# A change to a kernel

A Trainium2 kernel in raw Bass. Each change is traced through the code before it is run; then its result is given, and at the end why.

## The inputs

From the reference program:

~~~python
D_MODEL = 1024
BATCH = 1
SEQ = 512
DEPTH = 1
DEC_BATCH = 8
DEC_SEQ = 8
PAST_LEN = 4096
PAGE_SIZE = 128
N_META = 16
D_LRU = 1024
LRU_BLOCKS = 16
LRU_BW = D_LRU // LRU_BLOCKS
LRU_CONV = 4
LRU_C = 8.0
ML_HEADS = 4
D_ML = 1024
ML_DH = D_ML // ML_HEADS
MLSTM_CHUNK = 64
D_FF = 2816
FFN_CONV = 3
N_IN = D_LRU + 4 * D_ML + 2 * ML_HEADS + 2 * D_MODEL
EPS = 1e-6
kernel_name = "hawk_mlstm_parallel_gated_convffn_step"
~~~

The reference program's inputs, by name, type and shape:

~~~text
x_prompt: float32 [1, 512, 1024]
x_sample: float32 [8, 8, 1024]
state_lru_conv: float32 [1, 8, 3, 1024]
state_lru_h: float32 [1, 8, 1024]
state_mlstm_C: float32 [1, 8, 4, 256, 256]
state_mlstm_n: float32 [1, 8, 4, 256]
state_mlstm_m: float32 [1, 8, 4]
state_ffn_conv: float32 [1, 8, 2, 5632]
meta_tokens: float32 [16, 1024]
norm1_g: float32 [1, 1024]
w_in: float32 [1, 1024, 7176]
b_in: float32 [1, 7176]
lru_conv_w: float32 [1, 4, 1024]
lru_conv_b: float32 [1, 1024]
lru_w_r: float32 [1, 16, 64, 64]
lru_b_r: float32 [1, 1024]
lru_w_i: float32 [1, 16, 64, 64]
lru_b_i: float32 [1, 1024]
lru_lambda: float32 [1, 1024]
mlstm_head_g: float32 [1, 1024]
w_branch_a: float32 [1, 1024, 1024]
w_branch_b: float32 [1, 1024, 1024]
w_out: float32 [1, 1024, 1024]
norm2_g: float32 [1, 1024]
w_up: float32 [1, 1024, 5632]
ffn_conv_w: float32 [1, 3, 5632]
ffn_conv_b: float32 [1, 5632]
w_down: float32 [1, 2816, 1024]
final_g: float32 [1024]
~~~

## The kernel

This version passes the check below. Parts that the changes do not touch are left out, as marked.

~~~python
import numpy as np
import concourse.bass as bass
from concourse import mybir
from contextlib import ExitStack
F32 = mybir.dt.float32
F32R = mybir.dt.float32r
ALU = mybir.AluOpType
ACT = mybir.ActivationFunctionType
ds = bass.ds
D = 1024
P = 128
KT = D // P
SEQ, META = 512, 16
TP = SEQ + META
NB, LS = 8, 8
T = TP + NB * LS
HALF = T // 2
TT = -(-T // P)
LAST = T - (TT - 1) * P
TAIL = LAST - NB * LS
NS = NB + 1
HEADS, DH = 4, 256
LW, FW = 4, 3
FF = 2816
UPT = 2 * FF // P
# ... lines 26 to 32 left out
COL_F = COL_I + HEADS
COL_GA = COL_F + HEADS
COL_GB = COL_GA + D
C_N1, C_N2, C_BIN, C_BGA, C_BGB, C_CW, C_CB, C_BR, C_BI = 0, 8, 16, 56, 64, 72, 104, 112, 120
C_LAM, C_HG, C_H0 = 128, 136, 144
C_NS, C_FCB = 256, 320
C_FCW = (384, 384 + UPT, 512)
# ... lines 40 to 45 stand in the diff
B_WB = B_GB + 8
B_OUT = B_WB + 8
B_FFN = B_OUT + 8
# ... lines 49 to 57 stand in the diff
T_HEAD0 = T_WA + 8
T_PRE0 = T_HEAD0 + 8
T_HEAD = T_PRE0 + 5
# ... lines 61 to 66 left out
FC = -(-UPT // KT)
TB = 4 * T
SLOT = 4 * HK * P
class Chain:
    def __init__(self, eng, sem):
        self.eng, self.sem, self.base, self.n = eng, sem, 0, 0
    def __call__(self, ins):
        ins.then_inc(self.sem, 1)
        self.n += 1
        return ins
    def wait(self):
        self.eng.wait_ge(self.sem, self.base + self.n)
    def link(self, ins):
        self(ins)
        self.wait()
    def loop(self, first, last, per, body):
        start = self.n
        with self.eng.Fori(first, last) as i:
            self.base = start + per * (i - first)
            self.n = 0
            body(i)
            assert self.n == per, (self.n, per)
        self.base, self.n = 0, start + per * (last - first)
def flat(ap):
    return ap.rearrange("p o t -> p (o t)")
def hybrid_layer(nc, a, o):
    w_in, b_in = a["w_in"][0], a["b_in"][0]
    ctx = ExitStack()
    with ctx:
        base = 16512
        def sb(name, shape, off, dt=F32):
            return nc.alloc_sbuf_tensor_at(name, shape, dt, offset=base + off)
        def sem(name):
            return ctx.enter_context(nc.semaphore(name))
# ... lines 101 to 103 left out
        o_h = o_b + 8 * TB
# ... lines 105 to 120 left out
        resid = sb("resid", [P, 8, T], o_b)
        x_tok = sb("x_tok", [P, TT, D], o_h)
        rows = sb("rows", [P, NROW, P], o_h + 20480)
# ... lines 124 to 146 left out
        hsq = sb("h_sq", [P, 2, T], r + 2048 + 5 * TB)
# ... lines 148 to 159 left out
        xsq = sb("x_sq", [P, 2, T], o_c)
        rbc = sb("rstd", [P, T], o_c + 2 * TB)
        fout = sb("f_out", [18, 2, D], o_c + 3 * TB)
        gh = sb("gh", [P, HK, T], o_h, F32R)
        gl = sb("gl", [P, HK, T], o_h + HK * TB, F32R)
        r = o_h + 2 * HK * TB
        FP = FW - 1 + T
        up = sb("up", [P, 2, FP], r)
        cv = sb("conv", [P, 2, T], r + 4768)
        r += 4768 + 2 * TB
# ... lines 170 to 177 stand in the diff
        ones = sb("ones", [P, P], r + 512)
        mask = sb("mask", [P, 2, P], r + 1024)
        sel = sb("sel", [P, HEADS, P], r + 2048)
        gq = sb("gate_rows", [P, T], r + 4096)
        r += 4096 + TB
        nst = sb("n_state", [P, NS, 8], r)
        misc = sb("misc", [P, 256], r + 288)
        bd = sb("lru_gate_w", [P, 2, P], r + 1312)
        cp = [cp0, sb("c_prompt1", [P, 2, DH], r + 1312)]
        ss, rms, eps, one = misc[:, 0:5], misc[:, 8:13], misc[:, 16:17], misc[:, 17:18]
        qb, negc = misc[:, 24:32], misc[:, 32:40]
        lam = [misc[:, 40 + 8 * n:48 + 8 * n] for n in range(6)]
        ssf, rmsf = misc[:, 96:101], misc[:, 104:109]
        gbias = misc[0:HEADS, 112:114]
        mst = misc[0:HEADS, 120:128]
        mout = misc[0:HEADS, 128:137]
        ring = ctx.enter_context(nc.psum_tensor("ring", [P, 2, 2, 512], F32))
        bank = ctx.enter_context(nc.psum_tensor("bank", [P, 4, 512], F32))
        wide = [ring[:, s].rearrange("p h t -> p (h t)") for s in range(2)]
        bx = [bank[:, 0], bank[:, 1]]
        by = bank[:, 2]
        bz = bank[:, 3]
        def rt(s, rows_=slice(0, P)):
# ... lines 201 to 206 stand in the diff
            return ap.rearrange("p o (h t) -> p (o h) t", h=2)
        w_loaded = [sem("w_loaded0"), sem("w_loaded1")]
# ... lines 209 to 215 stand in the diff
        lam_abs, lam_exp, gate_abs, gate_exp, gates_ready = (
            sem("lam_abs"), sem("lam_exp"), sem("gate_abs"), sem("gate_exp"), sem("gates_ready"))
        bd_in, negc_ready = sem("bd_in"), sem("negc_ready")
        bd_zero, conv_done, lru_ps, lru_act, lru_q, lru_sq, lru_h, lru_hi, lru_lo_ = (
            sem("bd_zero"), sem("conv_done"), sem("lru_ps"), sem("lru_act"), sem("lru_q"),
            sem("lru_sq"), sem("lru_h"), sem("lru_hi"), sem("lru_lo"))
        c_in = [sem(f"c_in{n}") for n in range(4)]
        c_out = [sem(f"c_out{n}") for n in range(4)]
        cp_out = sem("cp_out")
        arg_part = sem("arg_part")
        scores, arg_done, w_done, p_done = sem("scores"), sem("arg_done"), sem("w_done"), sem("p_done")
        qe_done, kw_done, y_done, y_evicted, z_done, z_evicted = (
            sem("qe_done"), sem("kw_done"), sem("y_done"), sem("y_evicted"), sem("z_done"),
# ... lines 229 to 246 stand in the diff
            return T_HEAD + HT * (h - 1) + 7 if h else T_PRE0
        def fill_tile(h, n):
            return T_HEAD + HT * h + (n if n < 7 else 8 if h + 1 == HEADS else 12)
# ... lines 250 to 253 left out
        def _(sp):
# ... lines 255 to 269 left out
            def load_x(dst, sems):
                sp.dma_start(dst[0:META, 0], meta).then_inc(sems[0], 16)
                sp.dma_start(dst[META:P, 0], xp[0:P - META]).then_inc(sems[0], 16)
                for i in range(1, TT - 1):
                    sp.dma_start(dst[:, i], xp[P * i - META:P * i - META + P]).then_inc(sems[i], 16)
                sp.dma_start(dst[0:TAIL, TT - 1], xp[SEQ - TAIL:SEQ]).then_inc(sems[TT - 1], 16)
                sp.dma_start(dst[TAIL:LAST, TT - 1], xs).then_inc(sems[TT - 1], 16)
# ... lines 277 to 286 stand in the diff
                    (0, 120, aview(a["lru_b_i"][0])), (1, 0, aview(a["lru_lambda"][0])),
                    (1, 8, aview(a["mlstm_head_g"][0])),
                    (1, 16, a["state_lru_h"][0].rearrange("b (f c) -> (b f) c", c=P))))
            sp.wait_ge(gate_zero, 1)
            g0 = stage[:, 0, 0:D].rearrange("p (k m) -> p k m", m=P)
            for c0, at in ((COL_I, 0), (COL_F, 32)):
                sp.dma_start(g0[:, :, at:at + HEADS],
# ... lines 294 to 307 stand in the diff
            with nc.allow_non_contiguous_dma(reason="32 single values"):
                sp.dma_start(mst, a["state_mlstm_m"][0].rearrange("b h -> h b")).then_inc(gate_rows_in, 16)
            sp.wait_ge(w_lo, 1)
            load(2, 0, w_in, slice(P, 2 * P))
            def lru_load(p):
                for g, w in enumerate((a["lru_w_r"][0], a["lru_w_i"][0])):
                    for hf in range(2):
                        sp.dma_start(bd[BW * hf:BW * hf + BW, g, BW * hf:BW * hf + BW],
# ... lines 316 to 333 stand in the diff
            sp.dma_start(o["s_lru_conv"][0].rearrange("b j c -> (b j) c"), conv_out[3:27, :]).then_inc(lru_out, 16)
            sp.dma_start(o["p_lru_h"].rearrange("l b (f c) -> (l b f) c", c=P), h_out[0:8, :]).then_inc(lru_out, 16)
            sp.dma_start(o["s_lru_h"].rearrange("l b (f c) -> (l b f) c", c=P), h_out[8:72, :]).then_inc(lru_out, 16)
            def head_load(n):
                b = B_HEAD + n
                if n < 8 * HEADS:
                    h, part, j = n // 8, n % 8 // 2, n % 2
                    c0 = D * (1 + part) + DH * h + P * j
                else:
                    c0 = COL_GB + P * (n - 8 * HEADS)
# ... lines 344 to 358 left out
            with nc.allow_non_contiguous_dma(reason="32 single values"):
                sp.dma_start(o["s_mlstm_m"][0].rearrange("b h -> h b"), mout[:, 1:NS]).then_inc(m_out, 16)
            sp.wait_ge(tile_done, T_WA + 8)
# ... lines 362 to 394 left out
            sp.wait_ge(tile_evicted, T_NOUT + 1)
# ... lines 396 to 404 left out
            for h in range(2):
                b0 = B_FFN + B_HALF * h
# ... lines 407 to 411 left out
                if h == 0:
                    sp.wait_ge(tile_evicted, T_OUT + 8)
# ... lines 414 to 421 left out
                def fc_store(n):
                    sp.wait_ge(fc_evicted, n + 1)
# ... lines 424 to 432 left out
                else:
# ... lines 434 to 437 left out
                    for n in range(4, FC):
                        fc_store(n)
# ... lines 440 to 455 stand in the diff
            st = Chain(pool, pool_step)
            pool.memset(stage[:, 0, 0:D], 0.0).then_inc(gate_zero, 1)
            st.link(pool.memset(ident[:, :], 0.0))
            st.link(pool.memset(sel[:, :, :], 0.0))
            st.link(pool.memset(mask[:, :, :], 0.0))
            st.link(pool.memset(misc[:, :], 1.0))
            st.wait()
            st.link(pool.memset(eps, EPS))
            pool.memset(ones[:, :], 1.0).then_inc(const_done, 1)
# ... lines 465 to 473 left out
            st.wait()
            for b in range(NB):
                c0 = TAIL + LS * b
# ... lines 477 to 479 left out
            st.wait()
            pool.memset(bd[:, :, :], 0.0).then_inc(bd_zero, 1)
            pool.wait_ge(bd_zero, 1)
            st.wait()
            pool.memset(misc[:, 200:201], 0.0).then_inc(const_done, 1)
# ... lines 485 to 494 left out
            for h in range(2):
                b0 = B_FFN + B_HALF * h
# ... lines 497 to 499 left out
        def _(act):
            st = Chain(act, act_step)
            def hi(b, slot, n, t, loaded):
                act.wait_ge(w_loaded[slot], loaded)
                if t is not None:
                    act.wait_ge(tile_done, t)
                act.activation(whi[:, slot, 0:n], stage[:, slot, 0:n], ACT.Copy).then_inc(w_hi, 1)
# ... lines 507 to 510 left out
            def evict(t, out, in_, func, **kw_):
                act.wait_ge(tile_evicted, t)
                act.wait_ge(tile_done, t + 1)
                if not isinstance(t, int):
                    past()
                act.activation(out, in_, func, **kw_).then_inc(tile_evicted, 1)
            act.wait_ge(const_done, 1)
            for i in range(TT):
                n = P if i < TT - 1 else LAST
                act.wait_ge(x_in[i], 32 if i in (0, TT - 1) else 16)
                if i:
                    st.wait()
                st(act.activation(sq_tok[0:n, :], x_tok[0:n, i], ACT.Square, accum_out=ss[0:n, i:i + 1]))
                st.wait()
                act.activation(rms[0:n, i:i + 1], ss[0:n, i:i + 1], ACT.Sqrt, scale=1.0 / D,
# ... lines 526 to 541 stand in the diff
                act.activation(xh[:, f], wide[t % 2][:, 0:T], ACT.Copy, scale=cols[:, C_N1 + f:C_N1 + f + 1]
                               ).then_inc(xn_hi, 1)
            act.wait_ge(lam_abs, 1)
            act.activation(lam[0], lam[0], ACT.Exp, scale=-1.0).then_inc(lam_exp, 1)
            t = T_GATE
            act.wait_ge(gate_rows_in, 48)
            act.wait_ge(tile_done, t + 1)
            st(act.activation(h2(gs[:, 0, :]), bank[0:HEADS, 0:2, 0:HALF], ACT.Identity, bias=gbias[:, 0:1]))
            act.wait_ge(tile_evicted, t)
            act.activation(h2(gs[:, 1, :]), bank[32:32 + HEADS, 0:2, 0:HALF], ACT.Copy).then_inc(tile_evicted, 1)
            def lru_gates(p):
# ... lines 553 to 559 left out
                st.wait()
# ... lines 561 to 567 left out
            def lru_split(p):
                act.wait_ge(lru_h, p + 1)
                past()
                act.activation(flat(hh[:, ds(p, 1), :]), flat(uc[:, ds(p, 1), :]), ACT.Copy).then_inc(lru_hi, 1)
            def u_pair(i, first=False):
# ... lines 573 to 582 stand in the diff
                    lru_gates(i)
                    lru_root(i)
            def ga_pair(i):
                for j in range(2):
                    t, f = T_GA + 2 * i + j, 2 * i + j
                    hi(B_GA + f + 1, (B_GA + j + 1) % 2, D, t, 16 * i + loads_of(B_GA + j + 1))
                    if j == 0:
                        lru_gates(i + 4)
                        lru_root(i + 4)
                    else:
# ... lines 593 to 598 stand in the diff
            lru_split(3)
            st.loop(0, 4, 2, ga_pair)
            evict(T_LC, conv_out[:, :], wide[T_LC % 2][0:27, :], ACT.Copy)
            evict(T_LC + 1, h_out[:, :], wide[(T_LC + 1) % 2][0:72, 0:P], ACT.Copy)
            with act.Fori(0, 4) as i:
# ... lines 604 to 606 left out
            def project(n, t, between=None):
# ... lines 608 to 613 left out
                if n >= 8 * HEADS:
                    jj = n - 8 * HEADS
# ... lines 616 to 633 left out
            def prelude(h, t0):
# ... lines 635 to 639 left out
                for m in range(3):
                    t = t0 + 2 + m
                    w2 = wide[t % 2].rearrange("p (c w d) -> p c w d", w=2, d=DH)
                    act.wait_ge(tile_done, t + 1)
# ... lines 644 to 680 left out
            for f in range(8):
                if f == 6:
                    act.wait_ge(head_done, HEADS)
                act.activation(xh[:, f], hb[:, f], ACT.Copy).then_inc(hb_hi, 1)
            evict(T_NOUT, n_rows[:, :], wide[T_NOUT % 2][0:72, 0:P], ACT.Copy)
            def wb_pair(i, residual):
                for j in range(2):
# ... lines 688 to 691 left out
                    act.activation(flat(mh[:, ds(f, 1), :]), flat(merged[:, ds(f, 1), :]), ACT.Copy).then_inc(m_hi, 1)
# ... lines 693 to 703 left out
            def out_pair(i):
                for j in range(2):
                    b, t, f = B_OUT + 2 * i + j, T_OUT + 2 * i + j, 2 * i + j
                    hi(b + 1, (B_OUT + j + 1) % 2, D, t, 16 * i + loads_of(B_OUT + j + 1))
                    act.wait_ge(tile_evicted, t + 1)
                    past()
                    act.activation(flat(xh[:, ds(f, 1), :]), flat(resid[:, ds(f, 1), :]), ACT.Copy,
                                   scale=cols[:, ds(f + C_N2, 1)]).then_inc(x2_hi, 1)
# ... lines 712 to 718 stand in the diff
                def activate(i):
                    g = HK * h + i
                    act.wait_ge(gate_conv, g + 1)
# ... lines 722 to 725 left out
                    act.activation(flat(gh[:, ds(i, 1), :]), cv[:, 0], ACT.Copy).then_inc(g_hi, 1)
                def up_pair(i, first=False, last=False):
# ... lines 728 to 747 left out
                else:
                    for m in range(FC):
# ... lines 750 to 754 left out
                        act.activation(fout[:, m % 2, 0:w_], bank2(m % 2)[0:18, 0:w_], ACT.Copy).then_inc(fc_evicted, 1)
            for i in range(TT):
                n, t = P if i < TT - 1 else LAST, T_FIN + i
# ... lines 758 to 764 stand in the diff
                               ).then_inc(fin_rms, 1)
        @block.vector
        def _(dve):
            st = Chain(dve, dve_step)
            stt, ts, tt, cpy = dve.scalar_tensor_tensor, dve.tensor_scalar, dve.tensor_tensor, dve.tensor_copy
            def mul_add(out, in0, scalar, in1, op0=ALU.mult, op1=ALU.add):
                return stt(out=out, in0=in0, scalar=scalar, in1=in1, op0=op0, op1=op1)
            for i in range(TT):
                n = P if i < TT - 1 else LAST
# ... lines 774 to 776 left out
            dve.wait_ge(tile_evicted, T_XN)
            for f in range(8):
                dve.wait_ge(xn_hi, f + 1)
                mul_add(xl[:, f], wide[(T_XN + f) % 2][:, 0:T], cols[:, C_N1 + f:C_N1 + f + 1], xh[:, f].bitcast(F32),
# ... lines 781 to 787 stand in the diff
                st.link(tt(z, y, z2, ALU.mult))
                st.link(tt(z2, z, z, ALU.mult))
                st.link(ts(p, z2, 1.0 / (2 * LSE_TERMS + 1), None, ALU.mult))
                for m in range(LSE_TERMS - 1, 0, -1):
                    st.link(mul_add(p, p, 1.0 / (2 * m + 1), z2, ALU.add, ALU.mult))
                st.link(mul_add(p, p, 1.0, z, ALU.add, ALU.mult))
                st.link(ts(z, p, 2.0, None, ALU.mult))
            L_ = cols[:, C_LAM:C_LAM + 8]
            mul_add(lam[0], L_, -1.0, L_, ALU.mult, ALU.max).then_inc(lam_abs, 1)
            dve.wait_ge(lam_exp, 1)
            log1p_exp(*lam[0:4])
# ... lines 799 to 804 stand in the diff
                    uf, cf = u[:, ds(f, 1), :], uc[:, ds(f, 1), :]
                    w = [cols[:, ds(f + (C_CW + 8 * m), 1)] for m in range(LW)]
                    us = usamp[:, j]
                    for g in range(2):
                        hist = cols[:, C_LC[g]:C_LC[g] + 96].rearrange("p (b l f) -> p b l f", l=LW - 1, f=8)
                        st(cpy(us[:, 4 * g:4 * g + 4, 0:LW - 1],
                               hist[:, :, :, ds(f, 1)].rearrange("p b l o -> p b (l o)")))
                    st(cpy(us[:, :, LW - 1:], flat(uf)[:, LW - 1 + TP:UW].rearrange("p (b l) -> p b l", l=LS)))
# ... lines 813 to 819 left out
                    st.wait()
                    st(ts(cS, us[:, :, 0:LS], w[0], cols[:, ds(f + C_CB, 1)], ALU.mult, ALU.add))
                    for m in range(1, LW):
                        st(mul_add(cP, flat(uf)[:, m:m + TP], w[m], cP))
                        st.wait()
# ... lines 825 to 830 left out
            def first(ap):
# ... lines 832 to 834 left out
            def lru_square(p):
# ... lines 836 to 840 left out
                st.wait()
                mul_add(th[:, :], ri[:, 0], 1.0, th[:, :], ALU.add, ALU.mult).then_inc(lru_q, 1)
            def lru_scan(p):
# ... lines 844 to 850 left out
                st.wait()
                st(tt(first(i_), first(i_), r_[:, 0:NB], ALU.add))
                st(ts(first(a_), first(a_), 0.0, None, ALU.mult))
                st.wait()
# ... lines 855 to 857 left out
                st(cpy(hlast[:, :, ds(p, 1)].rearrange("p b o -> p (b o)"), flat(uc[:, ds(p, 1), TP - 1:T])[:, 0:65:LS]))
            def lru_lo(p):
                dve.wait_ge(lru_hi, p + 1)
                tt(flat(hl[:, ds(p, 1), :]), flat(uc[:, ds(p, 1), :]), flat(hh[:, ds(p, 1), :]).bitcast(F32),
                   ALU.subtract).then_inc(lru_lo_, 1)
            def u_pair(i, first_=False):
                conv(2 * i, 0)
                if first_:
# ... lines 866 to 876 stand in the diff
                lru_lo(i + 4)
            st.wait()
            u_pair(0, True)
            st.loop(1, 4, 2 * 12 + 2 + 5, u_pair)
            lru_lo(3)
            st.loop(0, 4, 2 + 5, ga_pair)
            dve.wait_ge(tile_evicted, T_WA)
            with dve.Fori(0, 4) as i:
                for j in range(2):
                    f = 2 * i + j
                    dve.wait_ge(tile_done, T_WA + f + 1)
                    m_ = merged[:, ds(f, 1), :]
                    tt(h2o(m_), rt((T_WA + j) % 2), h2o(m_), ALU.mult).then_inc(tile_evicted, 1)
            ig, f_, yy, s3, s4, s5 = (gs[:, m, :] for m in range(6))
            st.link(ts(f_, f_, gbias[:, 1:2], None, ALU.add))
            mul_add(yy, f_, -1.0, f_, ALU.mult, ALU.max).then_inc(gate_abs, 1)
# ... lines 893 to 939 left out
            for h in range(HEADS):
# ... lines 941 to 956 left out
                for c in range(TT):
                    n, L, c0 = 5 * h + c, P if c < 4 else LAST, P * c
# ... lines 959 to 976 left out
                    def update(m):
                        dve.wait_ge(z_done, kap + m + 1)
                        Z = bz if (m % 2 == 0) else bx[(n + 1) % 2]
                        if m == 0:
                            C = cpr[:, :, :].rearrange("p i v -> p (i v)")
                        else:
                            nb = NB * h + m - 1
                            C = cs[:, nb % 4].rearrange("p i v -> p (i v)")
                        if c == 0:
                            cpy(C, Z).then_inc(z_evicted, 1)
# ... lines 987 to 990 left out
                        mul_add(C, C, ebc[:, col:col + 1], Z).then_inc(z_evicted, 1)
# ... lines 992 to 1005 left out
                    if c == 0:
                        cpy(npr, by[:, 384:386]).then_inc(y_evicted, 1)
                    elif c < 4:
                        dve.wait_ge(y_evicted, n)
                        mul_add(npr, npr, ebc[:, c0 + L - 1:c0 + L], by[:, 384:386]).then_inc(y_evicted, 1)
                    else:
                        dec = ebc[:, TP - 1:T:LS].rearrange("p (b o) -> p b o", o=1)
                        nall = nst[:, :, 2 * h:2 * h + 2]
                        dve.wait_ge(y_evicted, n)
                        st.link(tt(ntmp[:, :, :], nall, dec.to_broadcast([P, NS, 2]), ALU.mult))
                        tt(nall, ntmp[:, :, :], by[:, 384:384 + 2 * NS].rearrange("p (i b) -> p b i", b=NS),
                           ALU.add).then_inc(y_evicted, 1)
                    if nu == 1:
                        update(0)
                dve.wait_ge(tile_evicted, pre + 2)
# ... lines 1021 to 1026 stand in the diff
            head_norm(HEADS - 1)
            dve.wait_ge(head_done, HEADS)
            for f in range(8):
                dve.wait_ge(hb_hi, f + 1)
                tt(xl[:, f], hb[:, f], xh[:, f].bitcast(F32), ALU.subtract).then_inc(hb_lo, 1)
            def wb_pair(i):
                for j in range(2):
                    f, t = 2 * i + j, T_WB + 2 * i + j
                    g_, m_ = gbs[:, ds(f, 1), :], merged[:, ds(f, 1), :]
                    dve.wait_ge(tile_done, t + 1)
                    dve.wait_ge(tile_evicted, t)
                    tt(h2o(g_), rt((T_WB + j) % 2), h2o(g_), ALU.mult).then_inc(tile_evicted, 1)
                    dve.wait_ge(tile_evicted, t + 1)
                    tt(flat(m_), flat(m_), flat(g_), ALU.add).then_inc(m_done, 1)
# ... lines 1041 to 1047 left out
            dve.wait_ge(tile_evicted, T_OUT)
            dve.wait_ge(res_evicted, 8)
            def out_pair(i):
                for j in range(2):
                    f, t = 2 * i + j, T_OUT + 2 * i + j
                    r_ = resid[:, ds(f, 1), :]
                    dve.wait_ge(tile_done, t + 1)
                    tt(h2o(r_), rt((T_OUT + j) % 2), h2o(r_), ALU.add).then_inc(tile_evicted, 1)
# ... lines 1056 to 1063 stand in the diff
            dve.wait_ge(rbc_done, 1)
            st.wait()
            for h in range(2):
                t0 = T_FFN + B_HALF * h
                def gated(i):
                    g = HK * h + i
                    st.wait()
                    dve.wait_ge(gelu_done, g + 1)
                    tt(cv[:, 0], cv[:, 0], cv[:, 1], ALU.mult).then_inc(prod_done, 1)
# ... lines 1073 to 1075 left out
                def up_pair(i, first=False):
                    if not first:
                        gated(i - 1)
                    for j in range(2):
# ... lines 1080 to 1082 left out
                        dve.wait_ge(tile_done, t + 1)
                        tt(h2(U[:, FW - 1:FP]), rt((t0 + j) % 2), h2(rbc[:, :]), ALU.mult).then_inc(tile_evicted, 1)
# ... lines 1085 to 1088 left out
                        dve.wait_ge(tile_evicted, t + 1)
# ... lines 1090 to 1099 left out
                        st.wait()
                        st(ts(cS, fs[:, :, 0:LS], w[0], bias, ALU.mult, ALU.add))
                        for m in range(1, FW):
                            st(mul_add(cP, U[:, m:m + TP], w[m], cP))
                            st.wait()
# ... lines 1105 to 1109 left out
                if h:
                    dve.wait_ge(tile_done, t0)
# ... lines 1112 to 1115 left out
                with dve.Fori(0, 4) as i:
                    for j in range(2):
                        t = t1 + 2 * i + j
                        r_ = resid[:, ds(2 * i + j, 1), :]
                        dve.wait_ge(tile_done, t + 1)
                        tt(h2o(r_), rt((t1 + j) % 2), h2o(r_), ALU.add).then_inc(tile_evicted, 1)
            dve.wait_ge(fg_in, 16)
            for i in range(TT):
# ... lines 1124 to 1132 stand in the diff
            def begin(t):
                if not isinstance(t, int) or t >= 2:
                    pe.wait_ge(tile_evicted, t - 1)
            def split_product(out, slot, kn, xh_, xl_, wait_k=None, ks=None):
                for kk in ks or range(kn):
                    if wait_k:
                        wait_k(kk)
                    for m, (w, x) in enumerate(((whi, xh_), (whi, xl_), (wlo, xh_))):
                        for hf in range(2):
                            last = pe.matmul(out(hf), w[:, slot, kk * P:kk * P + P], x[:, kk, HALF * hf:HALF * hf + HALF],
                                             start=kk == 0 and m == 0, stop=kk == kn - 1 and m == 2)
                return last
            def gemm(b, t, bslot, tslot, kn, xh_, xl_, wait_k=None):
                pe.wait_ge(w_lo, b + 1)
# ... lines 1147 to 1160 stand in the diff
                    n = P if i < TT - 1 else LAST
                    last = pe.transpose(dst[:, P * i:P * i + n], src[0:n, i, P * f:P * f + P], ident[0:n, 0:n])
                return last
            def gate_step(kk):
                pe.wait_ge(tile_evicted, T_XN + kk + 1)
                return split_product(lambda hf: bank[:, hf, 0:HALF], 0, KT, xh, xl, ks=[kk])
            for f in range(8):
                begin(T_XN + f)
                token_transposes(wide[(T_XN + f) % 2], f, x_tok).then_inc(tile_done, 1)
                if f == 2:
                    pe.wait_ge(w_lo, 1)
                if f >= 2:
# ... lines 1173 to 1178 stand in the diff
                if not isinstance(p, int):
                    pe.wait_ge(lru_act, 2 * p)
                for g in range(2):
                    for hf in range(2):
                        last = pe.matmul(bank[:, 2 * g + hf, 0:HALF], bd[:, g, :],
                                         flat(uc[:, ds(p, 1), HALF * hf:HALF * hf + HALF]), start=True, stop=True)
                last.then_inc(lru_ps, 1)
            def with_lru(b0, t0, i, p, at):
                for j in range(2):
                    if j == at:
                        lru_gates(p)
                    gemm(b0 + 2 * i + j, t0 + 2 * i + j, (b0 + j) % 2, (t0 + j) % 2, KT, xh, xl)
                if at == 2:
                    lru_gates(p)
            pe.wait_ge(tile_evicted, T_GATE + 1)
# ... lines 1194 to 1201 left out
            for f in range(8):
                last = pe.transpose(wide[t % 2][0:27, P * f:P * f + P], ulast[:, f, :], ident[:, :])
            last.then_inc(tile_done, 1)
            begin(t + 1)
            pe.transpose(wide[(t + 1) % 2][0:72, 0:P], stage[:, 0, D + 224:D + 224 + 72], ident[:, :]).then_inc(tile_done, 1)
# ... lines 1207 to 1211 left out
            def fill(h, n, ks=range(KT)):
# ... lines 1213 to 1216 left out
                last = split_product(lambda hf: ring[:, t % 2, hf, 0:HALF], b % 2, KT, xh, xl, ks=ks)
                if ks[-1] == KT - 1:
                    last.then_inc(tile_done, 1)
            def prelude(h, t0):
                s = h % 2
                for m, r0 in enumerate((64, 96)):
                    begin(t0 + m)
                    for hf in range(2):
                        last = pe.matmul(ring[:, (t0 + m) % 2, hf, 0:HALF], sel[r0:r0 + HEADS, h, :],
                                         gq[r0:r0 + HEADS, HALF * hf:HALF * hf + HALF], start=True, stop=True)
                    last.then_inc(tile_done, 1)
                for m in range(3):
                    t = t0 + 2 + m
                    begin(t)
                    for cc in range(2 if m < 2 else 1):
                        c = 2 * m + cc
                        L = P if c < 4 else LAST
                        for w_, src in enumerate((k[s], vf)):
                            for jj in range(2):
                                last = pe.transpose(wide[t % 2][0:L, 512 * cc + 256 * w_ + 128 * jj:][:, 0:P],
# ... lines 1237 to 1240 left out
            for h in range(HEADS):
                s, t0 = h % 2, T_HEAD + HT * h
                mixed = (5, 6) if h + 1 < HEADS else (5,)
                def score(c):
                    n, L, c0 = 5 * h + c, P if c < 4 else LAST, P * c
# ... lines 1246 to 1257 left out
                def values(c):
                    n, L, c0 = 5 * h + c, P if c < 4 else LAST, P * c
# ... lines 1260 to 1272 left out
                    first_ = L - 1 if c < 4 else TAIL - 1
                    for jj in range(2):
                        last = pe.matmul(by[:, 384 + nu * jj:384 + nu * jj + nu], kt[s][0:L, c, P * jj:P * jj + P],
                                         w[:, first_:first_ + LS * (nu - 1) + 1:LS], start=False, stop=True,
                                         skip_group_check=True)
                    def across(cols_, C, ncol=None):
                        for jj in range(2):
                            for ii in range(2):
                                last = pe.matmul(by[:, P * jj + cols_.start:P * jj + cols_.stop], C[:, ii, P * jj:P * jj + P],
                                                 qe[:, ii, c0 + cols_.start:c0 + cols_.stop], start=False, stop=ii == 1,
                                                 skip_group_check=True)
                        for ii in range(2 if ncol is not None else 0):
                            last = pe.matmul(by[:, 256 + cols_.start:256 + cols_.stop],
# ... lines 1286 to 1298 left out
                    if inter:
                        pe.wait_ge(qe_done, 3 * h + 3)
                        pe.wait_ge(z_evicted, kap)
                        last = across(slice(0, L if c < 4 else TAIL), cpr, nst[:, 0, 2 * h:2 * h + 2])
                    if c < 4:
                        last.then_inc(y_done, 1)
# ... lines 1305 to 1311 left out
                    for b in range(NB):
                        nb = NB * h + b
                        pe.wait_ge(c_in[nb % 4], 16 * (nb // 4 + 1))
                        last = across(slice(TAIL + LS * b, TAIL + LS * b + LS), cs[:, nb % 4])
                        if b == NB - 1:
                            last.then_inc(y_done, 1)
# ... lines 1318 to 1321 left out
                for c in range(TT):
                    values(c)
                    if c < 4:
                        score(c + 1)
# ... lines 1326 to 1337 stand in the diff
                    fill(h, 7)
                    norm_sums()
                else:
# ... lines 1341 to 1345 left out
            begin(t)
            pe.transpose(wide[t % 2][0:72, 0:P], nst[:, :, :].rearrange("p b n -> p (b n)"), ident[:, :]
                         ).then_inc(tile_done, 1)
            for f in range(8):
# ... lines 1350 to 1352 left out
                if f == 4:
                    pe.wait_ge(x2_in, 16 * 7)
                for e in range(2 if f >= 4 else 0):
                    n = 2 * f - 8 + e
                    if n >= 2:
                        pe.wait_ge(res_evicted, n - 1)
# ... lines 1359 to 1375 stand in the diff
                with pe.Fori(0, HK) as i:
                    for j in range(2):
                        gemm(b0 + 2 * i + j, t0 + 2 * i + j, (b0 + j) % 2, (t0 + j) % 2, KT, xh, xl)
                b1, t1 = b0 + 2 * HK, t0 + 2 * HK
                def arrived(kk):
                    pe.wait_ge(g_lo, HK * h + kk + 1)
                for m in range(8):
                    gemm(b1 + m, t1 + m, (b1 + m) % 2, (t1 + m) % 2, HK, gh, gl, arrived if m == 0 else None)
                    if h and 1 <= m <= FC:
                        n = m - 1
                        if n >= 2:
                            pe.wait_ge(fc_evicted, n - 1)
                        for ft in range(8 * n, min(8 * n + 8, UPT)):
                            last = pe.transpose(bank2(n % 2)[0:18, P * (ft - 8 * n):P * (ft - 8 * n) + P],
                                                flast[:, ft, :], ident[:, :])
                        last.then_inc(fc_done, 1)
# ... lines 1392 to 1400 stand in the diff
        "lru_w_r", "lru_b_r", "lru_w_i", "lru_b_i", "lru_lambda", "mlstm_head_g", "w_branch_a", "w_branch_b",
        "w_out", "norm2_g", "w_up", "ffn_conv_w", "ffn_conv_b", "w_down", "final_g"]
_OUTS = [("y_prompt", (1, SEQ, D)), ("y_sample", (NB, LS, D)),
# ... lines 1404 to 1416 left out
    for name, shape in _OUTS:
# ... lines 1418 to 1421 left out
~~~

## The check

Each version is built for the chip and then run in the instruction-level simulator with its race detector on. The run must end, and the outputs must be finite and agree with the reference within bounds. A version can fail by a data race, a semaphore race, a deadlock, NaN or inf, wrong values, a read of memory that it has not written, or a refusal by the build. The simulator fills memory that was never written with NaN and refuses most reads of bytes that still belong to an earlier tile.

## Change 1, to the kernel above

~~~diff
--- before.py
+++ after.py
@@ -40,6 +40,7 @@
 C_LC = (640, 768)
 C_FC = 896
 NROW = 15
+COL_GROUPS = ((0, 2), (2, 9), (9, NROW))
 ROWS = [128, 80, 108, 88, 44, 96, 96] + [88] * 8
 B_GATE, B_U, B_GA, B_WA, B_HEAD = 0, 1, 9, 17, 25
 B_GB = B_HEAD + 8 * HEADS
@@ -49,9 +50,10 @@
 B_HALF = 2 * HK + 8
 B_END = B_FFN + 2 * B_HALF
 T_COLS = 0
-T_XN = 4
+T_XN = 1
 T_GATE = T_XN + 8
-T_U = T_GATE + 1
+T_COLS2 = T_GATE + 1
+T_U = T_COLS2 + 2
 T_GA = T_U + 8
 T_LC = T_GA + 8
 T_WA = T_LC + 2
@@ -170,8 +172,8 @@
         fsamp = sb("f_samp", [P, 2, NB, FW - 1 + LS], r)
         flast = sb("f_last", [P, UPT, 18], r + 640)
         fgb = sb("final_g_b", [P, D], r + 640 + 72 * UPT)
-        y = sb("y", [P, 2, D], o_h)
-        fsq = sb("fin_sq", [P, D], o_h + 8192)
+        y = sb("y", [P, TT, D], o_h)
+        fsq = sb("fin_sq", [P, D], o_h + 4 * TT * D)
         cols = sb("cols", [P, NROW * P], o_p)
         r = o_p + 512 * NROW
         ident = sb("ident", [P, P], r)
@@ -201,6 +203,7 @@
             return ring[rows_, s, :, 0:HALF]
         def bank2(s):
             return bank[:, 2 * s:2 * s + 2].rearrange("p h t -> p (h t)")
+        final = [*wide, bank2(0), bank2(1)]
         def h2(ap):
             return ap.rearrange("p (h t) -> p h t", h=2)
         def h2o(ap):
@@ -209,7 +212,8 @@
         w_hi, w_lo = sem("w_hi"), sem("w_lo")
         tile_done, tile_evicted = sem("tile_done"), sem("tile_evicted")
         x_in = [sem(f"x_in{i}") for i in range(TT)]
-        rows_in, gate_rows_in, x2_in = sem("rows_in"), sem("gate_in"), sem("x2_in")
+        rows_in = [sem("rows_in0"), sem("rows_in1")]
+        gate_rows_in, x2_in = sem("gate_in"), sem("x2_in")
         const_done, gate_zero, sq_done, x_scaled, xn_hi = (
             sem("const_done"), sem("gate_zero"), sem("sq_done"), sem("x_scaled"), sem("xn_hi"))
         rms_done = sem("rms_done")
@@ -229,18 +233,20 @@
             sem("z_evicted"))
         guard_used, hsq_done, var_done, root_done, head_done = (
             sem("guard_used"), sem("hsq_done"), sem("var_done"), sem("root_done"), sem("head_done"))
+        hsum_done = sem("hsum_done")
         res_done, res_evicted, fc_done, fc_evicted = (
             sem("res_done"), sem("res_evicted"), sem("fc_done"), sem("fc_evicted"))
         hb_hi, hb_lo, m_done, m_hi, m_lo = (
             sem("hb_hi"), sem("hb_lo"), sem("m_done"), sem("m_hi"), sem("m_lo"))
-        xsq_done, ssum_part, x2_hi, x2_lo, frms, rbc_done = (
-            sem("xsq_done"), sem("ssum_part"), sem("x2_hi"), sem("x2_lo"),
+        sq_sum = sem("sq_sum")
+        xsq_done, ssum_done, x2_hi, x2_lo, frms, rbc_done = (
+            sem("xsq_done"), sem("ssum_done"), sem("x2_hi"), sem("x2_lo"),
             sem("frms"), sem("rbc_done"))
         gate_conv, gelu_done, prod_done, g_hi, g_lo = (
             sem("gate_conv"), sem("gelu_done"), sem("prod_done"), sem("g_hi"), sem("g_lo"))
         fin_rms = sem("fin_rms")
         fg_in = sem("fg_in")
-        y_out = [sem("y_out0"), sem("y_out1")]
+        y_out = sem("y_out")
         lru_out, n_out, m_out, f_out = sem("lru_out"), sem("n_out"), sem("m_out"), [sem("f_out0"), sem("f_out1")]
         act_step, dve_step, pool_step = sem("act_step"), sem("dve_step"), sem("pool_step")
         def prelude_tile(h):
@@ -277,10 +283,10 @@
             load_x(x_tok, x_in)
             def aview(ap):
                 return ap.rearrange("(r c) -> r c", c=P)
-            def params(group):
+            def params(arrived, group):
                 for rtile, r0, src in group:
-                    sp.dma_start(rows[r0:r0 + src.shape[0], rtile], src).then_inc(rows_in, 16)
-            params(((0, 0, aview(a["norm1_g"][0])), (0, 8, aview(a["norm2_g"][0])),
+                    sp.dma_start(rows[r0:r0 + src.shape[0], rtile], src).then_inc(arrived, 16)
+            params(rows_in[0], ((0, 0, aview(a["norm1_g"][0])), (0, 8, aview(a["norm2_g"][0])),
                     (0, 16, aview(b_in[0:5 * D])), (0, 56, aview(b_in[COL_GA:COL_GA + 2 * D])),
                     (0, 72, a["lru_conv_w"][0].rearrange("j (f c) -> (j f) c", c=P)),
                     (0, 104, aview(a["lru_conv_b"][0])), (0, 112, aview(a["lru_b_r"][0])),
@@ -294,14 +300,14 @@
                              w_in.rearrange("(k p) m -> p k m", p=P)[:, :, c0:c0 + HEADS]
                              ).then_inc(w_loaded[0], 16)
             load(1, 1, w_in, slice(0, P))
-            params(((2, 0, a["state_mlstm_n"][0].rearrange("b h (i c) -> (b h i) c", c=P)),
+            params(rows_in[1], ((2, 0, a["state_mlstm_n"][0].rearrange("b h (i c) -> (b h i) c", c=P)),
                     (2, 64, aview(a["ffn_conv_b"][0])),
                     (3, 0, a["ffn_conv_w"][0, 0:2].rearrange("j (f c) -> (j f) c", c=P)),
                     (4, 0, aview(a["ffn_conv_w"][0, 2])),
                     (5, 0, a["state_lru_conv"][0, 0:4].rearrange("b j (f c) -> (b j f) c", c=P)),
                     (6, 0, a["state_lru_conv"][0, 4:8].rearrange("b j (f c) -> (b j f) c", c=P))))
             sp.dma_start(rows[0:2 * UPT, 7:7 + NB],
-                         a["state_ffn_conv"][0].rearrange("b j (f c) -> (j f) b c", c=P)).then_inc(rows_in, 16)
+                         a["state_ffn_conv"][0].rearrange("b j (f c) -> (j f) b c", c=P)).then_inc(rows_in[1], 16)
             sp.wait_ge(const_done, 2)
             sp.dma_start(gbias[:, 0:1], b_in[COL_I:COL_F].rearrange("(h o) -> h o", o=1)).then_inc(gate_rows_in, 16)
             sp.dma_start(gbias[:, 1:2], b_in[COL_F:COL_GA].rearrange("(h o) -> h o", o=1)).then_inc(gate_rows_in, 16)
@@ -316,18 +322,18 @@
                                      w[ds(2 * p + hf, 1)].rearrange("o c d -> (o c) d")).then_inc(bd_in, 16)
             sp.wait_ge(bd_zero, 1)
             lru_load(0)
-            def with_lru(b0, c0, i, p):
+            def with_lru(b0, c0, i, p, after):
                 for j in range(2):
                     b = b0 + 2 * i + j
                     sp.wait_ge(w_lo, b - 1)
                     load(b, (b0 + j) % 2, w_in, ds(c0 + 256 * i + 128 * j, P))
-                    if j == 0:
+                    if j == after:
                         sp.wait_ge(lru_ps, p)
                         lru_load(p)
             with sp.Fori(1, 4) as i:
-                with_lru(B_U, 0, i, i)
+                with_lru(B_U, 0, i, i, 1)
             with sp.Fori(0, 4) as i:
-                with_lru(B_GA, COL_GA, i, i + 4)
+                with_lru(B_GA, COL_GA, i, i + 4, 0)
             stream(B_WA, a["w_branch_a"][0], 0)
             sp.wait_ge(tile_evicted, T_LC + 2)
             sp.dma_start(o["p_lru_conv"][0, 0], conv_out[0:3, :]).then_inc(lru_out, 16)
@@ -440,16 +446,15 @@
             yp, ys = o["y_prompt"][0], o["y_sample"].rearrange("b l d -> (b l) d")
             for i in range(TT):
                 sp.wait_ge(tile_evicted, T_FIN + i + 1)
-                s = y_out[i % 2]
                 if i == 0:
-                    sp.dma_start(yp[0:P - META], y[META:P, 0]).then_inc(s, 16)
+                    sp.dma_start(yp[0:P - META], y[META:P, 0]).then_inc(y_out, 16)
                 elif i < TT - 1:
-                    sp.dma_start(yp[P * i - META:P * i - META + P], y[:, i % 2]).then_inc(s, 16)
+                    sp.dma_start(yp[P * i - META:P * i - META + P], y[:, i]).then_inc(y_out, 16)
                 else:
-                    sp.dma_start(yp[SEQ - TAIL:SEQ], y[0:TAIL, i % 2]).then_inc(s, 16)
-                    sp.dma_start(ys, y[TAIL:LAST, i % 2]).then_inc(s, 16)
+                    sp.dma_start(yp[SEQ - TAIL:SEQ], y[0:TAIL, i]).then_inc(y_out, 16)
+                    sp.dma_start(ys, y[TAIL:LAST, i]).then_inc(y_out, 16)
             for s, n in ((lru_out, 4), (m_out, 2), (cp_out, 4), (n_out, 2), (f_out[0], 6), (f_out[1], 6),
-                         (y_out[0], 4), (y_out[1], 2)):
+                         (y_out, 6)):
                 sp.wait_ge(s, 16 * n)
         @block.gpsimd
         def _(pool):
@@ -526,16 +531,16 @@
                                bias=eps[0:n]).then_inc(rms_done, 1)
             hi(0, 0, D, None, 32)
             hi(1, 1, D, None, 16)
-            for g in range(4):
-                act.wait_ge(tile_done, T_COLS + g + 1)
-                ms = range(4 * g, min(4 * g + 4, NROW))
-                for m in ms:
+            def columns(t, m0, m1):
+                act.wait_ge(tile_done, t + 1)
+                for m in range(m0, m1):
                     ins = act.activation(cols[:, P * m:P * m + ROWS[m]],
-                                         wide[g % 2][:, P * (m % 4):P * (m % 4) + ROWS[m]], ACT.Copy)
-                    if m < ms[-1]:
+                                         wide[t % 2][:, P * (m - m0):P * (m - m0) + ROWS[m]], ACT.Copy)
+                    if m < m1 - 1:
                         st(ins)
                     else:
                         ins.then_inc(tile_evicted, 1)
+            columns(T_COLS, *COL_GROUPS[0])
             for f in range(8):
                 t = T_XN + f
                 act.wait_ge(tile_done, t + 1)
@@ -573,10 +578,11 @@
                 for j in range(2):
                     t, f = T_U + 2 * i + j, 2 * i + j
                     hi(B_U + f + 1, (B_U + j + 1) % 2, D, t, 16 * i + loads_of(B_U + j + 1))
+                    if j == 0 and not first:
+                        lru_split(i - 1)
                     if j == 1 and not first:
                         lru_gates(i)
                         lru_root(i)
-                        lru_split(i - 1)
                     evict(t, h2o(u[:, ds(f, 1), LW - 1:UW]), rt((T_U + j) % 2), ACT.Identity,
                           bias=cols[:, ds(f + C_BIN, 1)])
                 if first:
@@ -593,6 +599,9 @@
                         lru_split(i + 4)
                     evict(t, h2o(merged[:, ds(f, 1), :]), rt((T_GA + j) % 2), ACT.Sigmoid,
                           bias=cols[:, ds(f + C_BGA, 1)])
+            for n in range(2):
+                act.wait_ge(tile_evicted, T_COLS2 + n)
+                columns(T_COLS2 + n, *COL_GROUPS[1 + n])
             act.wait_ge(negc_ready, 1)
             u_pair(0, True)
             st.loop(1, 4, 2, u_pair)
@@ -712,7 +721,7 @@
                     act.activation(xsq[:, j], flat(resid[:, ds(f, 1), :]), ACT.Square).then_inc(xsq_done, 1)
             with act.Fori(0, 4) as i:
                 out_pair(i)
-            act.wait_ge(ssum_part, 8)
+            act.wait_ge(ssum_done, 1)
             act.activation(h2(rbc[:, :]), bank[:, 0:2, 0:HALF], ACT.Sqrt, scale=1.0 / D, bias=eps).then_inc(frms, 1)
             for h in range(2):
                 b0, t0 = B_FFN + B_HALF * h, T_FFN + B_HALF * h
@@ -758,7 +767,7 @@
                 act.wait_ge(tile_done, t + 1)
                 if i:
                     st.wait()
-                st(act.activation(fsq[0:n, :], wide[t % 2][0:n, :], ACT.Square,
+                st(act.activation(fsq[0:n, :], final[i % 4][0:n, :], ACT.Square,
                                   accum_out=ssf[0:n, i:i + 1]))
                 st.wait()
                 act.activation(rmsf[0:n, i:i + 1], ssf[0:n, i:i + 1], ACT.Sqrt, scale=1.0 / D, bias=eps[0:n]
@@ -781,7 +790,6 @@
                         ALU.mult, ALU.subtract).then_inc(tile_evicted, 1)
             st(ts(qb, cols[:, C_BIN + 8:C_BIN + 16], 1.0 / 16, None, ALU.mult))
             st(dve.memset(u[:, :, 0:LW - 1], 0.0))
-            st(cpy(nst[:, 1:NS, :], cols[:, C_NS:C_NS + 64].rearrange("p (b n) -> p b n", n=8)))
             def log1p_exp(y, z, z2, p):
                 st.link(ts(z, y, 2.0, None, ALU.add))
                 st.link(dve.reciprocal(z2, z))
@@ -799,6 +807,8 @@
             st.link(ts(lam[4], L_, -1.0, 0.0, ALU.mult, ALU.max))
             st.link(tt(lam[4], lam[4], lam[1], ALU.add))
             ts(negc, lam[4], -LRU_C, None, ALU.mult).then_inc(negc_ready, 1)
+            dve.wait_ge(tile_evicted, T_COLS2 + 2)
+            st(cpy(nst[:, 1:NS, :], cols[:, C_NS:C_NS + 64].rearrange("p (b n) -> p b n", n=8)))
             def conv(f, j):
                 if True:
                     dve.wait_ge(tile_evicted, T_U + 1 + f)
@@ -866,11 +876,10 @@
                     conv(2 * i + 1, 1)
                     lru_square(i)
                 else:
+                    lru_lo(i - 1)
                     lru_square(i)
                     conv(2 * i + 1, 1)
                 lru_scan(i)
-                if not first_:
-                    lru_lo(i - 1)
             def ga_pair(i):
                 lru_square(i + 4)
                 lru_scan(i + 4)
@@ -1021,6 +1030,8 @@
                 st.wait()
                 st.link(mul_add(qe[:, 0], den[:, :], -1.0, den[:, :], ALU.mult, ALU.max))
                 st.link(tt(qe[:, 0], qe[:, 0], gbc[:, :], ALU.max))
+                dve.wait_ge(hsq_done, h + 1)
+                tt(hsq[:, 0], hsq[:, 0], hsq[:, 1], ALU.add).then_inc(hsum_done, 1)
                 mul_add(den[:, :], qe[:, 0], EPS, qe[:, 0], ALU.mult, ALU.mult).then_inc(guard_used, 1)
                 dve.wait_ge(guard_used, h + 1)
             head_variance(HEADS - 1)
@@ -1056,8 +1067,13 @@
                     dve.wait_ge(x2_hi, f + 1)
                     mul_add(flat(xl[:, ds(f, 1), :]), flat(r_), cols[:, ds(f + C_N2, 1)],
                             flat(xh[:, ds(f, 1), :]).bitcast(F32), ALU.mult, ALU.subtract).then_inc(x2_lo, 1)
-            with dve.Fori(0, 4) as i:
-                out_pair(i)
+                    dve.wait_ge(xsq_done, f + 1)
+                    st.wait()
+                    st(tt(rbc[:, :], rbc[:, :], xsq[:, j], ALU.add))
+            st(dve.memset(rbc[:, :], 0.0))
+            st.loop(0, 4, 2, out_pair)
+            st.wait()
+            dve.memset(misc[:, 204:205], 0.0).then_inc(sq_sum, 1)
             dve.wait_ge(frms, 1)
             dve.reciprocal(rbc[:, :], rbc[:, :]).then_inc(rbc_done, 1)
             st(dve.memset(up[:, :, 0:FW - 1], 0.0))
@@ -1124,9 +1140,7 @@
                 n, t = P if i < TT - 1 else LAST, T_FIN + i
                 dve.wait_ge(fin_rms, i + 1)
                 st.link(dve.reciprocal(rmsf[0:n, i:i + 1], rmsf[0:n, i:i + 1]))
-                if i >= 2:
-                    dve.wait_ge(y_out[i % 2], 16 * (i // 2))
-                mul_add(y[0:n, i % 2], wide[t % 2][0:n, :], rmsf[0:n, i:i + 1], fgb[0:n, :], ALU.mult, ALU.mult
+                mul_add(y[0:n, i], final[i % 4][0:n, :], rmsf[0:n, i:i + 1], fgb[0:n, :], ALU.mult, ALU.mult
                         ).then_inc(tile_evicted, 1)
         @block.tensor
         def _(pe):
@@ -1147,14 +1161,14 @@
                 begin(t)
                 split_product(lambda hf: ring[:, tslot, hf, 0:HALF], bslot, kn, xh_, xl_, wait_k).then_inc(tile_done, 1)
             pe.wait_ge(const_done, 2)
-            pe.wait_ge(rows_in, 16 * 18)
-            for g in range(4):
-                t = T_COLS + g
+            def row_transposes(t, m0, m1):
                 begin(t)
-                for m in range(4 * g, min(4 * g + 4, NROW)):
-                    last = pe.transpose(wide[t % 2][:, P * (m - 4 * g):P * (m - 4 * g) + ROWS[m]],
+                for m in range(m0, m1):
+                    last = pe.transpose(wide[t % 2][:, P * (m - m0):P * (m - m0) + ROWS[m]],
                                         rows[0:ROWS[m], m, :], ident[0:ROWS[m], 0:ROWS[m]])
                 last.then_inc(tile_done, 1)
+            pe.wait_ge(rows_in[0], 16 * 11)
+            row_transposes(T_COLS, *COL_GROUPS[0])
             pe.wait_ge(x_scaled, TT)
             def token_transposes(dst, f, src):
                 for i in range(TT):
@@ -1173,6 +1187,9 @@
                     gate_step(f - 2)
             gate_step(6)
             gate_step(7).then_inc(tile_done, 1)
+            pe.wait_ge(rows_in[1], 16 * 7)
+            for n in range(2):
+                row_transposes(T_COLS2 + n, *COL_GROUPS[1 + n])
             def lru_gates(p):
                 pe.wait_ge(conv_done, p + 1)
                 pe.wait_ge(bd_in, 64 * (p + 1))
@@ -1326,12 +1343,11 @@
                         fill(h, c + 1)
                 def norm_sums():
                     t = norm_tile(h)
-                    pe.wait_ge(hsq_done, h + 1)
+                    pe.wait_ge(hsum_done, h + 1)
                     begin(t)
                     for hf in range(2):
-                        for jj in range(2):
-                            last = pe.matmul(ring[:, t % 2, hf, 0:HALF], ones[:, :],
-                                             hsq[:, jj, HALF * hf:HALF * hf + HALF], start=jj == 0, stop=jj == 1)
+                        last = pe.matmul(ring[:, t % 2, hf, 0:HALF], ones[:, :], hsq[:, 0, HALF * hf:HALF * hf + HALF],
+                                         start=True, stop=True)
                     last.then_inc(tile_done, 1)
                 if h + 1 < HEADS:
                     prelude(h + 1, t0 + 7)
@@ -1359,17 +1375,12 @@
                     token_transposes(bank2(e), n, x_tok2).then_inc(res_done, 1)
             pe.wait_ge(res_evicted, 8)
             pe.wait_ge(m_lo, 8)
-            def sum_squares(f):
-                pe.wait_ge(xsq_done, f + 1)
-                for hf in range(2):
-                    last = pe.matmul(bank[:, hf, 0:HALF], ones[:, :], xsq[:, f % 2, HALF * hf:HALF * hf + HALF],
-                                     start=f == 0, stop=f == 7)
-                last.then_inc(ssum_part, 1)
             for f in range(8):
                 gemm(B_OUT + f, T_OUT + f, (B_OUT + f) % 2, (T_OUT + f) % 2, KT, mh, ml)
-                if f:
-                    sum_squares(f - 1)
-            sum_squares(7)
+            pe.wait_ge(sq_sum, 1)
+            for hf in range(2):
+                last = pe.matmul(bank[:, hf, 0:HALF], ones[:, :], rbc[:, HALF * hf:HALF * hf + HALF], start=True, stop=True)
+            last.then_inc(ssum_done, 1)
             pe.wait_ge(x2_lo, 8)
             for h in range(2):
                 b0, t0 = B_FFN + B_HALF * h, T_FFN + B_HALF * h
@@ -1392,9 +1403,12 @@
             pe.wait_ge(tile_evicted, T_FIN)
             for i in range(TT):
                 n, t = P if i < TT - 1 else LAST, T_FIN + i
-                begin(t)
+                if i >= 4:
+                    pe.wait_ge(tile_evicted, t - 3)
+                elif i == 2:
+                    pe.wait_ge(fc_evicted, FC)
                 for f in range(8):
-                    last = pe.transpose(wide[t % 2][0:n, P * f:P * f + P], resid[:, f, P * i:P * i + n], ident[:, :])
+                    last = pe.transpose(final[i % 4][0:n, P * f:P * f + P], resid[:, f, P * i:P * i + n], ident[:, :])
                 last.then_inc(tile_done, 1)
 _INS = ["x_prompt", "x_sample", "state_lru_conv", "state_lru_h", "state_mlstm_C", "state_mlstm_n",
         "state_mlstm_m", "state_ffn_conv", "meta_tokens", "norm1_g", "w_in", "b_in", "lru_conv_w", "lru_conv_b",
~~~

### Trace

1. Hunks in order.
- a. `COL_GROUPS` = (0,2), (2,9), (9,15).
- b. `T_XN` goes from 4 to 1, so `T_GATE`=9, `T_COLS2`=10, `T_U`=12, formerly 13. Later tiles drop by one, which flips their parity.
- c. `y` gets TT=5 slots; `fsq` moves to o_h+20480.
- d. `final` = wide[0], wide[1], bank2(0), bank2(1).
- e. Semaphores: `rows_in` split in two, new `hsum_done` and `sq_sum`, `ssum_part` becomes `ssum_done`, one `y_out`.
- f. SP: parameter loads name their semaphore; `lru_load` moves to j==1 in the U loop; y stores use slot i.
- g. ACT: `columns`, `lru_split(i-1)` at j==0, a wait on `ssum_done`, `final[i % 4]`.
- h. DVE: the `nst` copy and `lru_lo(i-1)` move; `hsq` is summed; `xsq` accumulates into `rbc`; the `y_out` wait goes.
- i. PE: `row_transposes`, a single `hsq` matmul per half, `sum_squares` removed, new final waits.

2. Do the row counts match? The first `params` group has 8+3=11 DMAs, matching `16 * 11`. The second has 6 plus the state DMA, 7, matching `16 * 7`. Together they give the old 18, and each wait takes a full count. Group (2,9) ends at column 128·6+88=856 and group (9,15) at 728, both inside 1024; each transpose stays in one 128-column slot.

3. Tiles 10 and 11. PE tile 10 writes wide[0] after `begin(10)`, tile_evicted≥9, which is DVE's eviction of tile 8 (f=7, wide[0]). Tile 11 writes wide[1] after tile_evicted≥10, ACT's gate eviction. ACT waits tile_evicted≥10, evicts to 11, waits ≥11, evicts to 12. Tile 12 (wide[0]) needs ≥11 and tile 13 (wide[1]) needs ≥12. Both slots are free by then.

4. Early readers of `cols`. `C_N1`, `C_BIN`, `C_LAM`=128 lie in row tiles 0 and 1, copied before DVE's `wait_ge(tile_evicted, T_XN)`=1. `C_NS`=256 is row tile 2, and the `nst` copy follows `wait_ge(tile_evicted, T_COLS2 + 2)`=12. The non-final copies of `columns` increment `act_step`, and the last one on the same in-order ScalarE queue increments tile_evicted, as in the old loop. `C_LC` is read in `conv` after ≥13. No early reader is left on the late groups.

5. LRU reorder: a cycle? For i=1, ACT at j=0 runs `hi`, then `lru_split(0)`, waiting lru_h≥1. That comes from `lru_scan(0)` in DVE's first pair, which needs only ACT's first pair, already issued. DVE i=1 runs `conv(2,0)` (needs ACT's j=0 eviction, after the split), `lru_lo(0)` (lru_hi≥1, met), then `lru_square(1)`. SP at i=1 now loads block B_U+3 before waiting lru_ps≥1, which only delays `bd`. PE `lru_gates(1)` waits bd_in≥128, and `lru_load(1)` needs w_lo≥3 and lru_ps≥1, both earlier events. At i=3 `lru_split(2)` runs inside the loop and `lru_split(3)` after it. The PE call sites with `at` are left out. No cycle appears in the printed lines.

6. `hsq` sum. DVE waits `hsq_done`≥h+1, adds, increments `hsum_done`; PE waits `hsum_done`≥h+1. The ACT writer of `hsq` and the place of its increment are left out, so neither a cycle nor the guard on reuse can be traced there.

7. `rbc` first write. `st(dve.memset(rbc...))` precedes the loop. `Chain.loop` sets start=n including the memset, so trip i=0, j=0 has `st.wait()` at value start, covering the memset. At j=1 it waits start+1, the previous add; trip 3, j=1 waits start+7. Two increments per trip match `per`=2. After the loop `st.wait()` at start+8 precedes `sq_sum`. The memset follows `wait_ge(tile_evicted, T_OUT)` and `res_evicted`≥8; earlier owners of o_c+2·TB are left out. PE reads `rbc` after `sq_sum`, ACT overwrites it after `ssum_done`, DVE after `frms`. That chain holds.

8. `xsq` reuse. `xsq` has two slots: ACT writes `xsq[:, j]` for f=2i+j, so f=0 and f=2 both use slot 0. Before the change the reader was PE `sum_squares(f-1)`, issued after gemm f. So `sum_squares(0)` came before gemm 2 on the PE, and a wait on tile T_OUT+2 being done or evicted put ACT's f=2 write after that read. The Trainium skill, "TensorE: Matmul & The Clock Gate", states that matmuls start and end in program order. The reader is now DVE: `st(tt(rbc[:, :], rbc[:, :], xsq[:, j], ALU.add))`, call it add(f), signalling only `dve_step`. Does ACT's Square for f=2 follow add(0)?
DVE order: evict(0), lo(0), add(0); then wait tile_done, evict(1), lo(1), `st.wait()`, add(1); evict(2). The `st.wait()` before add(1) has value start+1, so add(0) has completed before add(1) issues, and evict(2) comes after. ACT at f=2 runs `act.wait_ge(tile_evicted, t + 1)`, which is evict(2), before the Copy and the Square. So add(0) → DVE wait → evict(2) → ACT Square(2). For f=3: the `st.wait()` before add(2) covers add(1), and evict(3) follows. For f=7: the wait before add(6) covers add(5), then evict(7). The overwrite is ordered by completed semaphore waits on every trip. The read side has `xsq_done`≥f+1. One ACT line just before the Square may be hidden by the gap at 712; `out_pair` ends at `x2_hi` and the hunk begins at the Square, and the old file numbers the Square 712, directly after 711. No wait on `ssum_part` lies between.

9. PSUM `bank[:, 0:2]` for the sum: PE passed `res_evicted`≥8, `start=True, stop=True` per bank, HALF=296≤512. Legal and ordered. Summing squares in fp32 on DVE changes only rounding.

10. Final tiles. i=0,1 write wide[0], wide[1] after tile_evicted≥T_FIN, all earlier ring tiles evicted, so parity is irrelevant. i=2 writes bank2(0) after `fc_evicted`≥FC=6, all ACT reads of both bank pairs; i=3 follows on the PE queue. i=4 writes wide[0] after tile_evicted≥T_FIN+1, DVE's eviction of i=0, which followed `fin_rms`≥1 and so ACT's Square read. ACT and DVE reads of one tile are separated by `fin_rms`; PE writes go to other banks. DVE increments tile_evicted five times in order. Each transpose is 128 columns inside one bank.

11. `y` and `fsq` space. TB=2368, HK=11. `y` covers o_h to o_h+20480 and `fsq` up to o_h+24576, inside `gh`, which ends at o_h+26048. `gh` was last read by the down gemms, finished before tile_evicted≥T_FIN, and both writers follow tile_done≥T_FIN+1. `fgb` lies past 2·HK·TB. Each y slot is written once, so the dropped `y_out` wait guarded nothing that remains. Stores number 1+3+2=6, and the only wait is the full 96.

12. `rows` at o_h+20480 is now read later, by tiles 10 and 11. A later owner of those bytes, such as `uc`, is written only behind tile 12; the aliasing allocations at lines 124 to 146 are left out. DVE's `memset(u...)` runs before those transposes, and the address of `u` is left out.

13. Weighing. No printed line yields a fault. The riskiest new access is the DVE read of `xsq[:, j]` against ACT's next Square, closed by `st.wait()` before each add together with `act.wait_ge(tile_evicted, t + 1)`. The later read of `rows` and the `hsq` guard depend on omitted lines. The forecast is a pass.

Verdict before the run: it passes the check (chance of passing: 66 in 100).

### Result

The version failed with a data race.

~~~text
RaceCondition: Single-core race (core 0)
READ(cols_113) without proper synchronization with prior op WRITE(cols_113) which is Activation instruction #13, but this READ is only synchronized with Activation instructions through #10.
Prior Instruction I-889 : ACT Activation wait:S[tile_done]>=1 out=[dt.float32@cols_113_set:[[1920, 128], [1, 128]]] in=[dt.float32@ring_set:[[2048, 128], [1, 128]], 0, 1, 0] func=ActivationFunctionType.Copy  update:S[act_step]++1
Current Instruction I-892 : ACT Activation wait:S[tile_done]>=2 out=[dt.float32r@xh_52_set:[[4736, 128], [1, 592]]] in=[dt.float32@ring_set+1024:[[2048, 128], [1, 592]], 0, dt.float32@cols_113_set:[[1920, 128], [1, 1]], 0] func=ActivationFunctionType.Copy  update:S[xn_hi]++1
~~~

## Trying a fix

The prior write, I-889, is the ScalarE copy of row tile 0 into `cols`: 128 columns, `tile_done`>=1, signalling `act_step`. I-892 is the first `xh` copy, on the same engine, with `cols` column 0 as its scale; it waits only for `tile_done`>=2. Formerly `T_XN` was 4, and `begin` of tiles 2 to 4 made TensorE wait for the column evictions before `tile_done`>=5. With `T_XN = 1` tile 1 has t<2, so `begin` waits for nothing and `tile_done`>=2 says nothing about the copies. A repair must make ScalarE wait for its own `cols` writes. `tile_evicted`>=`T_XN` is signalled by the group's last copy, behind I-889, and is what VectorE already awaits; one wait before the loop covers all eight scales. Groups 2 and 3 have no such printed ScalarE reader nearby.

~~~diff
--- before.py
+++ after.py
@@ -542,4 +542,5 @@
                         ins.then_inc(tile_evicted, 1)
             columns(T_COLS, *COL_GROUPS[0])
+            act.wait_ge(tile_evicted, T_XN)
             for f in range(8):
                 t = T_XN + f
~~~

The first increment of `tile_evicted` comes from the last group 0 copy, so the new wait orders both copies before every `xh` scale read. VectorE adds to that semaphore only after its own wait for `T_XN`, so no uncounted increment races, and the copy needs nothing later, so no deadlock arises. The remaining risk is a second fault behind this early one: `rows` is read later, and the owners of its bytes and of `rbc` stand partly in left-out lines. A pass is more likely. Chance of passing: 75 in 100.

The patched version passed the check.

The run confirms that waiting for the last copy's increment also covers the earlier `cols` copy; the patched version was not run on a chip. It cures the fault at its source. The change stays whole; ScalarE alone gets a new wait, for its two copies. "the column evictions" is too wide: `begin(4)` awaited three of the four. The clean run also reports nothing on `rows` or `rbc`, the risks forecast.

## Why change 1 failed

The deciding rule comes from the message: queue order does not synchronize a same-engine read with an earlier write. The Trainium skill, "VectorE: DVE Perf Modes", agrees and says AWS's compiler also requires a semaphore there. Before the change only the detour through TensorE supplied one.

Harm on a chip is unclear: that page measured stale scalar operands between adjacent instructions and none with one VectorE op between; here the m=1 copy intervenes.

The trace in hindsight. Step 4 is true as written but stopped short: "`C_N1`, `C_BIN`, `C_LAM`=128 lie in row tiles 0 and 1, copied before DVE's `wait_ge(tile_evicted, T_XN)`=1." It checked only DVE's readers of `cols`. ACT's own `scale=cols[:, C_N1 + f:C_N1 + f + 1]`, in the loop right after the new `columns` call, was never paired with its writer. "as in the old loop" is true of the increments, but not of what had carried them back to ACT.

Step 3 started at tiles 10 and 11 and skipped tiles 0 and 1. Running `begin(T_XN + f)` for f=0 against `if not isinstance(t, int) or t >= 2` would have shown the lost wait.

Step 13's "No printed line yields a fault" is therefore false. The counts in steps 1 to 3, 7, 10 and 11 hold on recount. The `xsq` ordering of step 8 also holds, and those lines stand unchanged in the patched version.

To carry over. When tile numbers are shifted, re-evaluate each guarded wait (such as `t >= 2`) at the new first values and list the orderings it carried through another engine. Any operand that an engine other than TensorE reads after writing it, a scale or bias pointer included, needs a chain of semaphore waits from that write to the read, directly or through another engine, or an explicit drain between them.
